# A change to a kernel

A Trainium2 kernel in raw Bass. Each change is traced through the code before it is run; then its result is given, and at the end why.

## The inputs

From the reference program:

~~~python
D_MODEL = 1024
BATCH = 1
SEQ = 256
DEPTH = 2
GRID_W = 64
CTX_LEN = 256
EPS = 1e-6
F32 = jnp.float32
MLA_HEADS = 4
MLA_Q_RANK = 256
MLA_KV_RANK = 128
MLA_NOPE = 64
MLA_ROPE = 32
MLA_V = 64
MLA_QK = MLA_NOPE + MLA_ROPE
Q_BLOCK = 128
ROPE_BASE = 10000.0
HG_HEADS = 4
HG_DK = 64
HG_DV = 64
ML_HEADS = 4
ML_DK = 64
ML_DV = 64
RT_HEADS = 4
RT_DK = 64
RT_DV = 64
CHUNK = 64
N_BRANCH = 4
BRANCH_W = 256
D_FF = 4 * D_MODEL
IN_SIZES = (
    MLA_Q_RANK, MLA_KV_RANK, MLA_ROPE,
    HG_HEADS * HG_DK, HG_HEADS * HG_DV, HG_HEADS * HG_DK, HG_HEADS * HG_DK, HG_HEADS * HG_DV,
    ML_HEADS * ML_DK, ML_HEADS * ML_DK, ML_HEADS * ML_DV, ML_HEADS * ML_DV, 4 * ML_HEADS,
    RT_HEADS * RT_DK, RT_HEADS * RT_DK, RT_HEADS * RT_DV, RT_HEADS * RT_DV,
    N_BRANCH * D_MODEL,
)
IN_WIDTH = sum(IN_SIZES)
kernel_name = 'hybrid_mla_hgrn2_mlstm_retention_dit'
~~~

The reference program's inputs, by name, type and shape:

~~~text
x: float32 [1, 256, 1024]
c: float32 [1, 1024]
ctx: float32 [1, 256, 1024]
c_ctx: float32 [1024]
w_mod: float32 [2, 1024, 6144]
b_mod: float32 [2, 6144]
norm1_g: float32 [2, 1024]
norm2_g: float32 [2, 1024]
w_in: float32 [2, 1024, 7856]
mla_qa_g: float32 [2, 256]
mla_kva_g: float32 [2, 128]
w_uq: float32 [2, 256, 384]
w_ukv: float32 [2, 128, 512]
mla_qn_g: float32 [2, 96]
mla_kn_g: float32 [2, 96]
hg_lb_raw: float32 [2, 256]
hg_norm_g: float32 [2, 64]
ml_gate_b: float32 [2, 16]
ml_norm_g: float32 [2, 64]
rt_decay_logit: float32 [2, 2, 4]
rt_norm_g: float32 [2, 64]
w_branch: float32 [2, 4, 256, 1024]
w_out: float32 [2, 1024, 1024]
w_ff1: float32 [2, 1024, 4096]
w_ff2: float32 [2, 4096, 1024]
~~~

## The kernel

This version passes the check below. Parts that the changes do not touch are left out, as marked.

~~~python
from contextlib import ExitStack
import concourse.bass as bass
from concourse import mybir
ALU = mybir.AluOpType
ACT = mybir.ActivationFunctionType
F32 = mybir.dt.float32
F32R = mybir.dt.float32r
BF16 = mybir.dt.bfloat16
U16 = mybir.dt.uint16
AX_X = mybir.AxisListType.X
P = 128
D = 1024
# ... lines 13 to 16 left out
PADDED = {"H": 128, "X": 128}
T = 512
DEPTH = 2
# ... lines 20 to 25 left out
MERGES = [(l, n, m) for l in range(DEPTH) for n in (2 - 1, 2, 3, 0) for m in range(KD)]
SLOTS = 3
# ... lines 28 to 35 left out
MLA, HG, ML, RT = range(4)
# ... lines 37 to 49 left out
    def at(self, event):
        return self.sem, self.reached.get(event, 1)
def in_turns(columns):
    return columns.rearrange("p (two t) -> p t two", two=2)
def from_turns(columns):
    return columns.rearrange("p (t two) -> p two t", two=2)
def by_halves(columns):
    return columns.rearrange("p (two t) -> p two t", two=2)
def extra(l, stage, i):
# ... lines 59 to 62 left out
    if stage == "in":
        return [("mod", 0, 12 + IN_EXTRA.index(i))] if i in IN_EXTRA else []
# ... lines 65 to 78 left out
           [([2], [3]), ([4, 5], [6, 7])]]
AHEAD = [3, 1]
PARTED = [("in", n) for n in ("hff", "hfb", "hv", "hg", "mq", "mk", "mv", "mo", "rq", "rk", "rv", "rg")]
# ... lines 82 to 90 stand in the diff
    kind, j = part[0], part[-1]
    if kind == "in":
        return j, l, 3 if j in VALUES else 1
    return ("wo", l, 2 * j + 1) if kind == "out" else ("gt", l, part[1], 2 * j + 1)
def before_part(l, part):
    n = PARTED.index(part) - 2
    if n >= 0:
        return part_product(l, PARTED[n])
    return part_product(l - 1, PARTED[n]) if l else None
def next_part(part):
    return PARTED[PARTED.index(part) + 1]
# ... lines 102 to 109 left out
def weight_plan():
    plan = []
    for l in range(DEPTH):
        for n in ("hff", "hfb", "hq", "hv", "hg", "mq", "mk", "mv", "mo", "rq", "rk", "rv", "rg"):
            plan += [("in", l, n)] + extra(l, "in", n)
        plan += gate_blocks(l, HG)
        plan += [("in", l, "kv"), ("in", l, "ql")] + gate_blocks(l, ML, [0]) + [("up", l)]
        plan += gate_blocks(l, ML, [1, 2, 3])
        for n in (RT, MLA):
# ... lines 119 to 133 left out
for _n, _w in (("ident", 128), ("ones", 128), ("upto", 128), ("from", 128), ("rotm", 128),
# ... lines 135 to 141 left out
def build(nc, io, reached):
    with ExitStack() as ctx:
        def sb(name, cols, dt=F32):
            return ctx.enter_context(nc.sbuf_tensor(name, [P, cols], dt))
# ... lines 146 to 155 left out
        SG = sb("SG", 3 * T)[:, :].rearrange("p (a t) -> p a t", a=3)
# ... lines 157 to 172 left out
        with ExitStack() as shared:
            H, OUT, ACC, arena, X, ring, crow = [shared.enter_context(nc.sbuf_tensor(name, [P, units * T + PADDED.get(name, 0)], F32))
                                  for name, units in (("H", KD), ("OUT", 4), ("ACC", KD), ("arena", 45), ("X", KD),
                                                      ("ring", SLOTS * SLOT // T), ("crow", 4))]
        parts = ctx.enter_context(nc.sbuf_tensor("parts", [P, (3 * KD + 4 + 45 + SLOTS * SLOT // T + 4) * T + sum(PADDED.values())], F32R))
        def place_of(i):
            return i * T + sum(PADDED.get(name, 0) for name, first in BEGINS.items() if i >= first)
        whi.append(parts[:, place_of(88):place_of(88) + 4 * T])
        crow = crow[:, :].rearrange("p (s k) -> p s k", s=2)
        X = X[:, PADDED["X"]:].rearrange("p (k t) -> p k t", k=KD)
        H = H[:, PADDED["H"]:].rearrange("p (k t) -> p k t", k=KD)
        ACC = ACC[:, :].rearrange("p (k t) -> p k t", k=KD)
        OUT = OUT[:, :].rearrange("p (n j t) -> p n j t", n=2, j=2)
        PS = [ctx.enter_context(nc.psum_tensor(f"ps{b}", [P, T], F32)) for b in range(ROTATING + 2)]
        def unit(i, n=1):
            return arena[:, i * T:(i + n) * T]
# ... lines 189 to 193 left out
        def tab(name, rows=P):
            a, b = TF[name]
            return tf[0:rows, a:b]
# ... lines 197 to 209 left out
        def home(b):
            return ACC[:, 2:6].rearrange("p k t -> p (k t)") if b == 15 else unit(HOMES[b], 4)
        def part(i, n):
            return parts[:, place_of(i):place_of(i) + n * T]
# ... lines 214 to 230 left out
        MG_W = part(12, 2)[:, 0:KD * 96].rearrange("p (k c) -> p k c", k=KD)
        XR = unit(0, KD).rearrange("p (k t) -> p k t", k=KD)
        def branch_high(n, j):
            return part(20 + BRANCH_HIGH[n][j % 2], 1).rearrange("p (k c) -> p k c", k=2)
        def branch_low(l, n, j):
            return low_of(l, ("gate", n, j))[:, 2048:2560].rearrange("p (k c) -> p k c", k=2)
# ... lines 237 to 245 stand in the diff
            return from_turns(columns)
        def in_order(l, m, columns):
# ... lines 248 to 253 stand in the diff
            a = place_of(73) + (place[part_key(l, part)] % SLOTS) * SLOT
            return parts[:, a:a + SLOT]
# ... lines 256 to 290 left out
        RADF = RTAB[:, 0:1024]
        RADB = RTAB[:, 1024:2048]
# ... lines 293 to 299 stand in the diff
        AKV = unit(24)
        AV = unit(25, 2).rearrange("p (s f) -> p s f", s=4)
        AQ, AK = [unit(i, 3).rearrange("p (b t) -> p b t", b=3) for i in (28, 31)]
        AROPE = unit(28, 6).rearrange("p (x b t) -> p x b t", x=2, b=3)[:, :, 2, 0:LAT]
        ASQ = [[unit(i) for i in units] for units in ((36, 37, 38), (39, 34, 35))]
# ... lines 305 to 338 left out
        s_og = signal("branch_gated")
# ... lines 340 to 403 left out
        def weights(pe, key, cols=None):
# ... lines 405 to 423 left out
        def _(pe):
            turn = [0]
            holder = {}
            def bank(name, fixed=None):
                b = ROTATING + fixed if fixed is not None else turn[0] % ROTATING
                turn[0] += fixed is None
                before = holder.get(b)
                if before is not None and frees:
                    sig, event = frees[before]
                    pe.wait_ge(*signals[sig].at(event))
# ... lines 434 to 444 stand in the diff
                kind, c = part[0], 256
                if kind == "in":
# ... lines 447 to 449 left out
            def parted(key, l, part, j, x_hi, x_lo, n, first=None, m=P, fixed=None):
# ... lines 451 to 453 left out
                for k in range(KD):
# ... lines 455 to 458 left out
                    hi, lo = [in_turns(x[:, k, 0:n]) for x in (x_hi, x_lo)]
# ... lines 460 to 463 left out
            def value_step(l, name, j, k, ps):
# ... lines 465 to 468 left out
                hi, lo = in_turns(w_hi[:, k, :]), in_turns(w_lo[:, k, :])
# ... lines 470 to 485 left out
            def gate_products(l):
# ... lines 487 to 489 left out
                for k in range(KD):
                    for x in (M_HI[l], M_LO[l]):
                        last = pe.matmul(ps[0:96, :], MG_W[:, k, :], in_turns(x[:, k, :]), start=(k == 0 and x is M_HI[l]),
                                         stop=(k == KD - 1 and x is M_LO[l]))
                last.then_inc(*product.up(("mgp", l)))
            def gate_columns(l):
                pe.wait_ge(*s_pa.at(("mgc", l)))
                ps = bank(("mg", l, 0))
                for i in range(4):
                    for r in (FW, BW):
                        last = pe.matmul(ps[r, i * 16:(i + 1) * 16], SG[64:96, 0, i * P + r.start:i * P + r.stop],
# ... lines 501 to 574 left out
            def last_output_tiles(l):
                w_hi, w_lo = split(l, ("out", 3))
                for s in range(2):
                    a = slice(s * LAT, (s + 1) * LAT)
                    for m in (KD - 2, KD - 1):
# ... lines 580 to 582 left out
                        if s and m == KD - 1:
                            half_sum(l, 1, 0)
                        for k in range(KD):
                            if s == 0 and m == KD - 2 and k % 4 == 0:
                                pe.wait_ge(*s_ml.at(("w", l, ("out", 3), k // 4)))
                            hi, lo = [in_turns(x[:, k, a]) for x in (A_HI, A_LO)]
# ... lines 589 to 593 left out
            def half_sum(l, w, s):
                ps = bank(("ss", l, w, s), fixed=s)
                a = slice(s * LAT, (s + 1) * LAT)
                pe.wait_ge(*s_sum.at(("sum", l, w, KD - 2, s)))
                pe.matmul(ps[:, 0:LAT], tab("ones"), ACC[:, 0, a], start=True, stop=False)
                pe.wait_ge(*s_sq.at(("sq", l, w, KD - 1, s)))
                pe.matmul(ps[:, 0:LAT], tab("ones"), ACC[:, KD - 1, a], start=False, stop=True)\
                    .then_inc(*product.up(("ss", l, w, s)))
            def ff_first_halves(l):
                tiles = [(f, j, bank(ff_product(l, f, j))) for f in range(2) for j in range(2)]
                for s in range(2):
                    a = slice(s * LAT, (s + 1) * LAT)
                    for k in range(KD):
                        pe.wait_ge(*s_h.at(("h", l, 1, k, s)))
                        for f, j, ps in tiles:
# ... lines 609 to 611 left out
                            pe.matmul(ps[:, a], w_hi, in_turns(H_HI[:, k, a]), start=(k == 0), stop=False)
                            pe.matmul(ps[:, a], w_lo, in_turns(H_HI[:, k, a]), start=False, stop=False)
                        pe.wait_ge(*s_hl.at(("hl", l, k, s)))
                        for f, j, ps in tiles:
                            w_hi = ff_parts(l, f)[0].rearrange("p (k c) -> p k c", k=KD)[:, k, j * P:(j + 1) * P]
                            last = pe.matmul(ps[:, a], w_hi, in_turns(H_LO[:, k, a]), start=False, stop=(k == KD - 1))
                            if s and k == KD - 1:
                                last.then_inc(*product.up(ff_product(l, f, j)))
                        if s == 0 and k == 2:
                            half_sum(l, 1, 1)
            def norm_sum(l, w):
                n = T if (w == 0 or l == 0) else LAT
                if l == 0 and w == 0:
                    ps = bank(("ss", l, w, 0), fixed=0)
                    pe.wait_ge(*s_sum.at(("sum", l, w, "all")))
                    pe.matmul(ps[:, 0:n], tab("ones"), ACC[:, 0, 0:n], start=True, stop=True)\
# ... lines 628 to 632 left out
                for s, a, ps in sums:
                    pe.matmul(ps[:, 0:LAT], tab("ones"), ACC[:, 0, a], start=True, stop=False)
                for s, a, ps in sums:
                    pe.wait_ge(*s_sq.at(("sq", l, w, KD - 1, s)))
                    pe.matmul(ps[:, 0:LAT], tab("ones"), ACC[:, KD - 1, a], start=False, stop=True)\
                        .then_inc(*product.up(("ss", l, w, s)))
                busy(("norm", l, w), 5)
# ... lines 640 to 647 stand in the diff
                weights(pe, ("gate", l, n, j))
                parted(("gt", l, n, m), l, ("gate", n, j), i, M_HI[l], M_LO[l], T if l == 0 else LAT,
                       fixed=m % 2 if n in (HG, ML) else None)
            def merge(l, n, ms=range(KD), ahead=()):
                nt = T if l == 0 else LAT
                last_round = 1 if l == 0 else 0
                for m in ms:
                    j, i = divmod(m, 2)
                    slot = weights(pe, ("gate", l, n, j))
# ... lines 657 to 668 stand in the diff
                w_hi, w_lo = branch_high(n, j), branch_low(l, n, j)
                x_hi, x_lo = OUT_HI[n], OUT_LO[n]
                key = ("br", l, n, 2 * j + i)
                ps = bank(key)
                c = slice(i * P, (i + 1) * P)
                if i == 0:
                    pe.wait_ge(*s_ml.at(("branch", l, n, j)))
                for k in range(2):
                    if i + j == 0:
                        pe.wait_ge(*s_ml.at(("out", l, n, k)))
                    hi, lo = [in_turns(x[:, k, 0:nt]) for x in (x_hi, x_lo)]
# ... lines 680 to 683 left out
            def branch_turn(n, l, g):
                pe.wait_ge(*s_ov.at(("on", n, l, g)))
                ps = bank(("ot", n, l, g))
                for j in range(2):
                    for i in range(2):
                        last = pe.transpose(ps[:, (2 * j + i) * P:(2 * j + i + 1) * P],
                                            RS[:, g, (2 * i + j) * P:(2 * i + j + 1) * P], tab("ident"))
# ... lines 691 to 790 left out
            def hgrn_values(l):
# ... lines 792 to 795 left out
                for j in range(2):
# ... lines 797 to 812 left out
                    last.then_inc(*product.up(("o", HG, l, j)))
# ... lines 814 to 828 left out
            def mlstm_rows(l):
                pe.wait_ge(*s_lv.at(("before", l, 1, 3)))
# ... lines 831 to 836 left out
            def mlstm_turn(l):
                for r, src in enumerate((GP, FP)):
                    pe.wait_ge(*s_lv.at(("cols", l, r)))
# ... lines 840 to 916 left out
            def retention_values(l, j):
# ... lines 918 to 928 left out
                last.then_inc(*product.up(("o", RT, l, j)))
# ... lines 930 to 1035 left out
            def ff_multiply(l, f):
                nt = T if l == 0 else LAT
                kind, _, b, *half = ff_block(l, f)
                kt, width = (KD, 256) if kind == "ff1" else (16, P)
                w_hi, w_lo = [w.rearrange("p (k c) -> p k c", k=kt) for w in ff_parts(l, f)]
                x_hi, x_lo = (H_HI, H_LO) if kind == "ff1" else (HID_HI, HID_LO)
                for j in range(width // P):
# ... lines 1043 to 1045 left out
                    for k in range(kt):
                        if j == 0 and k % (kt // 2) == 0:
                            pe.wait_ge(*s_wlo.at((l, f, k // (kt // 2))))
# ... lines 1049 to 1155 left out
        def _(sp):
            def load(n):
                key = plan[n]
                if n >= SLOTS and blocks_last:
                    last = blocks_last[plan[n - SLOTS]]
                    before = plan[n - SLOTS]
# ... lines 1162 to 1196 left out
            for n in range(3, len(plan)):
# ... lines 1198 to 1201 left out
                if plan[n][0] == "gate" and plan[n][2:] == (HG, 1):
                    l = plan[n][1]
                    sp.wait_ge(*product.at(("o", HG, l, 1)))
# ... lines 1205 to 1217 left out
                if plan[n][0] == "gate" and plan[n][2:] == (RT, 2):
                    l = plan[n][1]
                    sp.wait_ge(*s_og.at(("og", RT, l, 1)))
# ... lines 1221 to 1224 left out
                    if l == 0:
                        sp.wait_ge(*product.at(("o", RT, 0, 1)))
                        sp.dma_start(unit(13, 4), io["c_rows"]).then_inc(s_crow_late.sem, 16)
                        load_home(16)
                if plan[n][0] == "up":
                    sp.wait_ge(*s_og.at(("og", HG, plan[n][1], 1)))
# ... lines 1231 to 1236 left out
        def _(act):
            def square(l, w, k):
# ... lines 1239 to 1241 left out
                if l > 0 or w > 0:
                    x = (l if w else l - 1, 0 if w else 1, k)
                    if k == KD - 1:
                        for s in range(n // LAT):
                            a = slice(s * LAT, (s + 1) * LAT)
                            act.wait_ge(*s_x.at(("x", *x) if (s + 1) * LAT == n else ("first", *x)))
                            act.activation(ACC[:, k, a], X[:, k, a], ACT.Square, scale=D ** -0.5)\
# ... lines 1249 to 1251 left out
                act.activation(ACC[:, k, 0:n], X[:, k, 0:n], ACT.Square, scale=D ** -0.5)\
                    .then_inc(*s_sq.up(("sq", l, w, k)))
            def root(l, w, s):
# ... lines 1255 to 1257 left out
                act.activation(RS[:, 0, a], ps[:, 0:LAT], ACT.Ln, bias=tab("eps")).then_inc(*s_sq.up(("ln", l, w, s)))
                act.wait_ge(*s_sq.at(("ln", l, w, s)))
                act.activation(RS[:, 0, a], RS[:, 0, a], ACT.Exp, scale=-0.5).then_inc(*s_sq.up(("rt", l, w, s)))
            def norm_halves(l):
                def half_square(k, s):
                    a = slice(s * LAT, (s + 1) * LAT)
                    act.wait_ge(*s_x.at(("x" if s else "first", l, 0, k)))
                    act.activation(ACC[:, k, a], X[:, k, a], ACT.Square, scale=D ** -0.5).then_inc(*s_sq.up(("sq", l, 1, k, s)))
# ... lines 1266 to 1270 left out
                act.preload_act_table_set("natural_log_exp_and_others")
                for k in range(KD - 2):
# ... lines 1273 to 1282 stand in the diff
                half_high(1, 0)
                half_square(KD - 1, 1)
# ... lines 1285 to 1290 left out
            def norm(l, w):
# ... lines 1292 to 1300 left out
                for k in range(KD) if w or l == 0 else [KD - 1]:
# ... lines 1302 to 1304 left out
                    if w == 1 and k in (4, 6):
                        split_high(l, k // 2 - 2)
# ... lines 1307 to 1309 left out
                for s in range(1 if l == 0 and w == 0 else n // LAT):
# ... lines 1311 to 1314 left out
                    act.activation(r, ps[:, 0:a.stop - a.start], ACT.Ln, bias=tab("eps")).then_inc(*s_sq.up(("ln", l, w, s)))
# ... lines 1316 to 1321 left out
                high, raw = (H_HI, NR) if w else (M_HI[l], ACC)
# ... lines 1323 to 1358 left out
            def part_high(l, part):
                before = before_part(l, part) if part in PARTED else None
                if before:
                    act.wait_ge(*product.at(before))
                if (l, part) == (1, PARTED[1]):
# ... lines 1364 to 1366 left out
                a, b = IN_COLS[part[1]] if part[0] == "in" else (0, 256)
                h = KD * (b - a) // 2
# ... lines 1369 to 1375 stand in the diff
                    act.activation(branch_high(n, j), raw[:, 2048:2560].rearrange("p (k c) -> p k c", k=2), ACT.Copy)\
                        .then_inc(*s_mh.up(("branch", l, n, j)))
# ... lines 1378 to 1384 stand in the diff
                for j in range(2 if l == 0 else 1):
                    for d, (rows, t) in enumerate(((FW, BW), (BW, FW))):
# ... lines 1387 to 1396 left out
            def gate_rows(l):
                ps = read(act, ("mgp", l))
                freed(("mgp", l), "projected_scalar", ("mgc", l))
                act.activation(by_halves(SG[0:96, 0, :]), from_turns(ps[0:96, :]), ACT.Copy).then_inc(*s_pa.up(("mgc", l)))
# ... lines 1401 to 1404 left out
            def merged_high(l, ks):
                nt = T if l == 0 else LAT
                for k in ks:
                    act.wait_ge(*s_ma.at(("acc", l, MLA, k)))
                    act.activation(by_halves(A_HI[:, k, inner(l)]), from_turns(ACC[:, k, 0:nt]), ACT.Copy, scale=0.5).then_inc(*s_mh.up(("a", l, k)))
            def split_high(l, f):
                if f == 2:
                    act.wait_ge(*product.at(("wo", l, 5)))
                elif f > 2:
                    act.wait_ge(*product.at(ff_product(l, f - 4 if f == 4 else f - 2)))
                raw = weights(act, ff_block(l, f))
                for x in range(2):
                    a = slice(1024 * x, 1024 * (x + 1))
                    act.activation(ff_parts(l, f)[0][:, a], raw[:, a], ACT.Copy).then_inc(*s_whi.up((l, f, x)))
# ... lines 1419 to 1430 left out
            def evac(l, name, j):
                nt = T if l == 0 else LAT
                key = (name, l, j)
                if name in ("hff", "hfb"):
                    ps = read(act, key)
                    keys, r = (EARLY, FW) if name == "hff" else (LATE, BW)
                    for i in range(2):
                        src = from_turns(ps[64 * i:64 * i + 64, :])
                        act.activation(by_halves(keys[r, 2 * j + i, :]), src, ACT.Sigmoid, scale=-1.0)
                        last = act.activation(by_halves(FT[r, 2 * j + i, :]), src, ACT.Sigmoid)
# ... lines 1441 to 1484 left out
            def branch_features(n, l):
# ... lines 1486 to 1494 left out
                for j in range(2):
                    ps = read(act, ("os", n, l, j))
                    freed(("os", n, l, j), "branch_raw", ("oln", n, l, j))
                    act.activation(RS[:, j, 0:nt], ps[:, 0:nt], ACT.Ln, bias=tab("eps")).then_inc(*s_oa.up(("oln", n, l, j)))
# ... lines 1499 to 1512 left out
            def gate(l, n, m):
# ... lines 1514 to 1517 left out
                if i >= 3:
                    before = MERGES[i - 3]
                    act.wait_ge(*(s_mv.at(("mp", *before)) if before[1] == HG else s_ma.at(("acc", *before))))
                act.activation(SG[:, i % 3, 0:nt], ps[:, 0:nt], ACT.Tanh, scale=0.5).then_inc(*s_sg.up(("sg", l, n, m)))
# ... lines 1522 to 1550 left out
            def mlstm(l):
# ... lines 1552 to 1557 left out
                for h in range(HEADS):
# ... lines 1559 to 1562 left out
                    merge(l, HG, HG_FILL[h])
# ... lines 1564 to 1576 left out
            def mla_keys(l):
                act.wait_ge(*s_og.at(("og", HG, l, 1)))
                ps = read(act, ("kv", l, 0))
                act.activation(by_halves(AKV), from_turns(ps[:, :]), ACT.Copy).then_inc(*s_aa.up(("kvc", l)))
                freed(("kv", l, 0), "mla_scalar", ("kvsq", l))
                act.activation(by_halves(SQ[:, 0, :]), from_turns(ps[:, :]), ACT.Square).then_inc(*s_aa.up(("kvsq", l)))
            def mla_latents(l):
                nt = T if l == 0 else LAT
                last_round = 1 if l == 0 else 0
                for j in range(2):
                    ps = read(act, ("ql", l, j))
                    act.activation(by_halves(AQL[:, j, 0:nt]), from_turns(ps[:, 0:nt]), ACT.Copy).then_inc(*s_aa.up(("qlc", l, j)))
                    if j:
                        act.wait_ge(*product.at(("ot", ML, l, 0)))
# ... lines 1591 to 1597 stand in the diff
                freed(("kvs", l), "mla_scalar", ("kvrt", l))
                act.activation(aroot[:, 0:4], ps[:, 0:4], ACT.Sqrt, bias=tab("eps"), scale=1.0 / 128)\
                    .then_inc(*s_aa.up(("kvrt", l)))
                ps = read(act, ("qls", l))
                freed(("qls", l), "mla_scalar", ("qlrt", l))
                act.activation(aroot[:, 4:4 + nt // P], ps[:, 0:nt // P], ACT.Sqrt, bias=tab("eps"), scale=1.0 / 256)\
# ... lines 1604 to 1606 left out
            def mla_head_norms(l):
# ... lines 1608 to 1622 left out
                for x in range(2):
# ... lines 1624 to 1627 left out
                    act.activation(r, ps[:, 0:n], ACT.Ln, bias=tab("eps")).then_inc(*s_aa.up(("hln", l, x)))
# ... lines 1629 to 1659 left out
            for l in range(DEPTH):
# ... lines 1661 to 1717 left out
                for t, (before, after) in enumerate(RT_FILL[l]):
# ... lines 1719 to 1726 left out
                    if not after:
                        gate(l, MLA, 1)
# ... lines 1729 to 1734 left out
                out_high(MLA, l)
                if l == 0:
                    gate(l, MLA, 2)
                merge(l, MLA, range(2 if l == 0 else 0, KD), ahead=[2] if l == 0 else [])
                merged_high(l, [KD - 2, KD - 1])
                norm(l, 1)
                split_high(l, 2)
                for f in range(FF_STEPS):
# ... lines 1743 to 1748 left out
                    if 0 < f and f + 2 < FF_STEPS:
                        split_high(l, f + 2)
# ... lines 1751 to 1755 left out
        def _(dve):
            def half_residual(l, m, s):
# ... lines 1758 to 1761 left out
                dve.scalar_tensor_tensor(out=by_halves(X[:, m, a]), in0=from_turns(ps[:, 0:LAT]), scalar=modv[:, l, 16 + m, s:s + 1],
                                         in1=by_halves(XR[:, m, a]), op0=ALU.mult, op1=ALU.add)\
                    .then_inc(*s_x.up(("x" if s else "first", l, 0, m)))
            def half_sum(l, s):
                a = slice(s * LAT, (s + 1) * LAT)
                k = KD - 2
                dve.wait_ge(*s_sq.at(("sq", l, 1, k, s)))
                dve.wait_ge(*s_sum.at(("sum", l, 1, k - 1)))
                dve.tensor_tensor(ACC[:, 0, a], ACC[:, 0, a], ACC[:, k, a], ALU.add).then_inc(*s_sum.up(("sum", l, 1, k, s)))
            def norm_halves(l):
# ... lines 1772 to 1781 left out
                                             in1=H_HI[:, k, a], op0=ALU.add, op1=ALU.subtract)\
                        .then_inc(*s_hl.up(("hl", l, k, s)))
# ... lines 1784 to 1797 stand in the diff
                for k in range(1, KD):
                    half_norm(k, 1)
                    half_low(k - 1, 1)
                half_low(KD - 1, 1)
            def norm(l, w):
# ... lines 1803 to 1806 left out
                if l == 0 and w == 0:
                    for k in range(1, KD, 2):
                        dve.wait_ge(*s_sq.at(("sq", l, w, k)))
                        dve.tensor_tensor(ACC[:, k - 1, :], ACC[:, k - 1, :], ACC[:, k, :], ALU.add)\
                            .then_inc(*s_sum.up(("sum", l, w, k)))
                        if k > 1:
                            dve.wait_ge(*s_sum.at(("sum", l, w, k)))
                            event = ("sum", l, w, "all" if k == KD - 1 else k - 1)
                            dve.tensor_tensor(ACC[:, 0, :], ACC[:, 0, :], ACC[:, k - 1, :], ALU.add).then_inc(*s_sum.up(event))
# ... lines 1816 to 1825 left out
                raw = NR if w else ACC
# ... lines 1827 to 1848 left out
            def input_low(l, w, k):
                n = T if (w == 0 or l == 0) else LAT
                raw, high, low = (NR, H_HI, H_LO) if w else (ACC, M_HI[l], M_LO[l])
# ... lines 1852 to 1861 left out
            def sum_square(l, w, k):
# ... lines 1863 to 1866 left out
                dve.tensor_tensor(ACC[:, 0, 0:n], ACC[:, 0, 0:n], ACC[:, k, 0:n], ALU.add)\
                    .then_inc(*s_sum.up(("sum", l, w, k)))
            def part_low(l, part, halves=range(2)):
# ... lines 1870 to 1873 left out
                h = KD * (b - a) // 2
                for x in halves:
# ... lines 1876 to 1882 stand in the diff
                                      branch_high(n, j), ALU.subtract).then_inc(*s_ml.up(("branch", l, n, j)))
            def out_low(n, l):
                nt = T if l == 0 else LAT
                for j in range(2):
                    dve.wait_ge(*s_mh.at(("out", l, n, j)))
                    dve.tensor_tensor(OUT_LO[n][:, j, 0:nt], OUT[:, n % 2, j, 0:nt], OUT_HI[n][:, j, 0:nt], ALU.subtract)\
                        .then_inc(*s_ml.up(("out", l, n, j)))
# ... lines 1890 to 1896 left out
            def merged_low(l, ks):
                nt = T if l == 0 else LAT
                for k in ks:
                    dve.wait_ge(*s_mh.at(("a", l, k)))
                    dve.scalar_tensor_tensor(out=by_halves(A_LO[:, k, inner(l)]), in0=from_turns(ACC[:, k, 0:nt]), scalar=0.5,
# ... lines 1902 to 1912 stand in the diff
                new_last[ff_block(l, f)] = ff_product(l, f) if f == 2 else (l, f, 1)
            def hidden(l, m):
# ... lines 1915 to 1917 left out
                dve.tensor_tensor(in_order(l, m, HID_LO[:, m % 16, inner(l)]), turned(l, m, SG[:, m % 3, 0:nt]),
                                  in_order(l, m, HID_HI[:, m % 16, inner(l)]), ALU.subtract)\
                    .then_inc(*s_f2.up(("hid", l, m)))
            def first_modulation(i):
# ... lines 1922 to 1925 left out
                dve.tensor_tensor(m, ps[:, 0:8].rearrange("p (j x s) -> p j x s", j=2, x=2),
                                  b.unsqueeze(3).broadcast_to([P, 2, 2, 2]), ALU.add).then_inc(*s_mod.up(("first", i)))
                dve.wait_ge(*s_mod.at(("first", i)))
                k = slice(2 * i, 2 * i + 2)
                dve.scalar_tensor_tensor(out=coefv[:, 0, 0, k], in0=modv[:, 0, 8 + 2 * i:10 + 2 * i, :], scalar=1.0,
                                         in1=prm(0, "g1")[:, k].unsqueeze(2).broadcast_to([P, 2, 2]),
# ... lines 1932 to 2081 left out
                dve.tensor_tensor(F_AT[2 * L], f[:, :, :, 0], f[:, :, :, 1], ALU.mult).then_inc(*s_hd.up(("gate", l, 2 * L)))
# ... lines 2083 to 2097 left out
            def branch_features(n, l):
                nt = T if l == 0 else LAT
                gain = prm(l, {HG: "hgn", RT: "rtn"}[n])
                gate, name = {HG: (HGT, "hg"), RT: (RG, "rg")}[n]
# ... lines 2102 to 2107 left out
                if n == HG:
                    part_low(l, ("gate", n, 0))
                for j in range(2):
                    dve.wait_ge(*s_ov.at(("on", n, l, j)))
                    dve.wait_ge(*s_pa.at((name, l, 1)))
                    dve.tensor_tensor(OUT[:, n % 2, j, 0:nt], RS[:, j, 0:nt], gate[:, j, 0:nt], ALU.mult)\
                        .then_inc(*s_og.up(("og", n, l, j)))
                out_low(n, l)
            def branch_tokens(l):
# ... lines 2117 to 2121 left out
                for g in rounds:
# ... lines 2123 to 2127 left out
                    dve.tensor_tensor(RS[:, g, :].rearrange("p (x f) -> p x f", f=HD),
                                      src.rearrange("p (x f) -> p x f", f=HD),
                                      r.unsqueeze(2).broadcast_to([P, 8, HD]), ALU.mult)\
                        .then_inc(*s_ov.up(("on", ML, l, g)))
                part_low(l, ("gate", ML, 0))
                for g in rounds:
                    a = slice(g * LAT, (g + 1) * LAT)
                    dve.wait_ge(*s_pa.at(("mo", l, 1)))
                    ps = read(dve, ("ot", ML, l, g))
                    freed(("ot", ML, l, g), "branch_gated", ("og", ML, l, g))
                    for j in range(2):
# ... lines 2139 to 2144 stand in the diff
                    if m % 2 == 0 and parts:
                        part_low(l, next_part(("gate", n, m // 2)))
# ... lines 2147 to 2154 stand in the diff
                        merged_low(l, [m - 2])
            def mlstm_gates(l):
                g = gates.rearrange("p s (d x h) -> p s d x h", d=2, x=2)
# ... lines 2158 to 2167 left out
                for d, seq in ((0, (2, 3, 0, 1)), (1, (3, 2, 1, 0))):
                    dve.wait_ge(*s_lv.at(("logf", l)))
                    last = dve.tensor_copy(lbefore[:, seq[1], d, :], logf[:, seq[0], d, :])
                    for i in (1, 2):
                        last.then_inc(*s_lv.up(("before", l, d, i)))
                        dve.wait_ge(*s_lv.at(("before", l, d, i)))
                        last = dve.tensor_tensor(lbefore[:, seq[i + 1], d, :], lbefore[:, seq[i], d, :],
                                                 logf[:, seq[i], d, :], ALU.add)
                    last.then_inc(*s_lv.up(("before", l, d, 3)))
            def mlstm_columns(l):
                g = gates.rearrange("p s (d x h) -> p s d x h", d=2, x=2)
                ps = read(dve, ("lF", l))
                freed(("lF", l), "mlstm_vector", ("cols", l, 0))
# ... lines 2181 to 2183 left out
                dve.tensor_copy(fp, f).then_inc(*s_lv.up(("cols", l, 1)))
                dve.tensor_tensor(gp, g[:, :, :, 0, :], f, ALU.subtract).then_inc(*s_lv.up(("cols", l, 0)))
# ... lines 2186 to 2204 left out
            def mlstm(l):
                nt = T if l == 0 else LAT
                nb = 6 if l == 0 else 4
                for h in range(HEADS):
# ... lines 2209 to 2228 left out
                    merge(l, HG, HG_FILL[h])
                mlstm_out(l, HEADS - 1)
            def mlstm_out(l, h):
                n = 4 if l == 0 else 2
                for d in range(2):
# ... lines 2234 to 2252 left out
                    dve.tensor_tensor(out, o[:, :, 0:HD], t.unsqueeze(2).broadcast_to([P, n, HD]), ALU.mult)\
# ... lines 2254 to 2263 left out
                        .then_inc(*s_rv.up(("lgam", l)))
            def retention_turn(l):
                for x, src in enumerate((RQ, RK)):
# ... lines 2267 to 2273 stand in the diff
                    dve.tensor_tensor(v, v, RCOS.unsqueeze(1).broadcast_to([P, 2, LAT]), ALU.mult)\
                        .then_inc(*s_rv.up(("cos", l, x)))
                    dve.wait_ge(*s_rv.at(("cos", l, x)))
                    dve.tensor_tensor(v, v, tmp, ALU.add).then_inc(*s_rv.up(("rot", l, x)))
                    dve.wait_ge(*s_rv.at(("rot", l, x)))
            def retention_probs(l, j):
                for b in range(3 if l == 0 else 2):
                    for h in (2 * j, 2 * j + 1):
# ... lines 2282 to 2285 left out
                        dve.scalar_tensor_tensor(out=RPTS[h][b], in0=ps[:, :], scalar=HD ** -0.5,
# ... lines 2287 to 2347 left out
                merge(l, ML, [3, 4])
            def mla_turn(l):
# ... lines 2350 to 2356 stand in the diff
                    .then_inc(*s_av.up(("cos", l)))
                dve.wait_ge(*s_av.at(("cos", l)))
                dve.tensor_tensor(AROPE, AROPE, tmp, ALU.add).then_inc(*s_av.up(("rope", l)))
# ... lines 2360 to 2369 left out
            def residual(l, product_key, event):
# ... lines 2371 to 2375 left out
                for s in range(nt // LAT):
# ... lines 2377 to 2379 left out
                    out, before = X[:, m, a], x[:, m, a]
                    value = from_turns(ps[:, 0:nt])
                    if l == 0:
                        value = value[:, s]
                    else:
                        out, before = by_halves(out), by_halves(before)
                    last = dve.scalar_tensor_tensor(out=out, in0=value, scalar=modv[:, l, 16 + 24 * w + m, s:s + 1],
                                                    in1=before, op0=ALU.mult, op1=ALU.add)
# ... lines 2388 to 2396 left out
            for l in range(DEPTH):
# ... lines 2398 to 2457 left out
                branch_features(HG, l)
# ... lines 2459 to 2461 left out
                merge(l, HG, [0, 1])
# ... lines 2463 to 2470 left out
                part_low(l, next_part(("gate", RT, 0)))
                branch_features(RT, l)
                for pair in range(2):
                    mla_max(l, 0, pair)
                merge(l, RT, [0, 1], parts=False)
                for t, (before, after) in enumerate(RT_FILL[l]):
                    merge(l, RT, before)
                    if not before:
                        part_low(l, next_part(("gate", MLA, 0)))
# ... lines 2480 to 2483 left out
                    merge(l, RT, after)
# ... lines 2485 to 2489 left out
                for j in range(2):
                    dve.wait_ge(*product.at(("ao", l, last_tile)))
                    dve.wait_ge(*s_oa.at(("rb", l, j)))
                    freed(("o", MLA, l, j), "branch_gated", ("og", MLA, l, j))
                    dve.tensor_tensor(OUT[:, MLA % 2, j, 0:nt], PS[ROTATING + j][:, 0:nt], RS[:, j, 0:nt], ALU.mult)\
                        .then_inc(*s_og.up(("og", MLA, l, j)))
                out_low(MLA, l)
                for m in range(KD):
                    merge(l, MLA, [m], parts=l > 0 or m > 0)
# ... lines 2499 to 2501 left out
                for m in range(KD if l else KD - 2):
# ... lines 2503 to 2511 left out
                    if m == 4:
                        split_low(l, 0)
# ... lines 2514 to 2520 stand in the diff
                for f in range(FF_STEPS):
                    kind, _, b, *half = ff_block(l, f)
# ... lines 2523 to 2526 left out
                    if 0 < f and f + 2 < FF_STEPS:
                        split_low(l, f + 2)
# ... lines 2529 to 2542 left out
        def _(pool):
            def merge(l, n, ms=range(KD)):
                nt = T if l == 0 else LAT
                for m in ms:
                    pool.wait_ge(*s_mv.at(("mp", l, n, m)))
                    before = MERGES[MERGES.index((l, n, m)) - KD]
                    if before[1] != HG:
                        pool.wait_ge(*s_ma.at(("acc", *before)))
                    pool.tensor_tensor(ACC[:, m, 0:nt], ACC[:, m, 0:nt], SG[:, MERGES.index((l, n, m)) % 3, 0:nt], ALU.add)\
                        .then_inc(*s_ma.up(("acc", l, n, m)))
            def hidden(l, m):
# ... lines 2554 to 2558 left out
                pool.tensor_tensor(SG[:, m % 3, 0:nt], r, r, ALU.mult).then_inc(*s_fp.up(("sq", l, m)))
# ... lines 2560 to 2602 left out
def tables():
# ... lines 2604 to 2617 left out
    def turn(m, start, half):
# ... lines 2619 to 2650 left out
def kernel(x, c, ctx, c_ctx, w_mod, b_mod, norm1_g, norm2_g, w_in, mla_qa_g, mla_kva_g, w_uq, w_ukv,
# ... lines 2652 to 2674 left out
    for l in range(DEPTH):
# ... lines 2676 to 2679 left out
        def cols(v):
# ... lines 2681 to 2735 left out
~~~

## The check

Each version is built for the chip and then run in the instruction-level simulator with its race detector on. The run must end, and the outputs must be finite and agree with the reference within bounds. A version can fail by a data race, a semaphore race, a deadlock, NaN or inf, wrong values, a read of memory that it has not written, or a refusal by the build. The simulator fills memory that was never written with NaN and refuses most reads of bytes that still belong to an earlier tile.

## Change 1, to the kernel above

~~~diff
--- before.py
+++ after.py
@@ -82,9 +82,11 @@
 PARTED += [("gate", HG, j) for j in range(4)] + [("in", "kv"), ("in", "ql")]
 PARTED += [("gate", n, j) for n in (ML, RT, MLA) for j in range(4)] + [("out", b) for b in range(4)]
 VALUES = ("hv", "mv", "rv")
-OUT_HIGH = {HG: 13, RT: 8, MLA: 17}
-BRANCH_HIGH = {HG: (15, 26), RT: (10, 11), MLA: (10, 11)}
+OUT_HIGH = {HG: 13, ML: 19, RT: 8, MLA: 17}
+BRANCH_HIGH = {HG: (15, 26), ML: (21, 44), RT: (10, 11), MLA: (10, 11)}
 FF_STEPS = 4 * KD
+def in_parts(l, n):
+    return n != ML or l == 0
 def part_key(l, part):
     return (part[0], l) + part[1:]
 def part_product(l, part):
@@ -237,9 +239,6 @@
         def branch_before(n, j):
             i = PARTED.index(("gate", n, j)) - 2
             before = PARTED[i]
-            return before[1:] if before[0] == "gate" and before[1] in OUT_HIGH else None
-        OUT_HI = {n: part(20 + i, 2).rearrange("p (j t) -> p j t", j=2) for n, i in OUT_HIGH.items()}
-        OUT_LO = {n: part(8 + 2 * (n % 2), 2).rearrange("p (j t) -> p j t", j=2) for n in OUT_HIGH}
         def turned(l, m, columns):
             if l == 0 and m < 4:
                 return columns.rearrange("p (s t two) -> p s two t", s=2, two=2)
@@ -248,6 +247,9 @@
             if l == 0 and m < 4:
                 return columns.rearrange("p (s two t) -> p s two t", s=2, two=2)
             return by_halves(columns)
+            return before[1:] if before[0] == "gate" else None
+        OUT_HI = {n: part(20 + i, 2).rearrange("p (j t) -> p j t", j=2) for n, i in OUT_HIGH.items()}
+        OUT_LO = {n: part(8 + 2 * (n % 2), 2).rearrange("p (j t) -> p j t", j=2) for n in OUT_HIGH}
         def high_of(part):
             return HQ_HI if part == ("in", "hq") else whi[PARTED.index(part) % 2]
         def low_of(l, part):
@@ -293,7 +295,7 @@
         RCOS, RSIN = RTAB[:, 2048:2304], RTAB[:, 2304:2560]
         RD = [unit(i, 2) for i in (13, 15, 40, 42)]
         RDB = unit(17, 2)
-        RPTS = [[unit(i) for i in units] for units in ((17, 18, 19), (20, 21, 22), (36, 37, 38), (23, 24, 39))]
+        RPTS = [[unit(i) for i in units] for units in ((8, 9, 12), (17, 18, 22), (36, 37, 38), (23, 24, 39))]
         QL_SQ = [SQ[:, 1, :], RS[:, 0, :]]
         ACOS, ASIN = unit(27)[:, 0:LAT], unit(27)[:, LAT:T]
         AQL = unit(22, 2).rearrange("p (j t) -> p j t", j=2)
@@ -434,11 +436,10 @@
                 holder[b] = name
                 new_banks[name] = b
                 return PS[b]
-            def dense(name, w, cols, rhs, kt, n, m=P, turn=False):
+            def dense(name, w, cols, rhs, kt, n, m=P):
                 ps = bank(name)
                 for k in range(kt):
-                    x = rhs[:, k, 0:n]
-                    last = pe.matmul(ps[0:m, 0:n], w[:, k, cols:cols + m], in_turns(x) if turn else x,
+                    last = pe.matmul(ps[0:m, 0:n], w[:, k, cols:cols + m], rhs[:, k, 0:n],
                                      start=(k == 0), stop=(k == kt - 1))
                 last.then_inc(*product.up(name))
             def split(l, part):
@@ -640,8 +641,7 @@
             def spread(key, columns, nt, m=P):
                 ps = bank(key)
                 for s in range(nt):
-                    last = pe.matmul(ps[0:m, s * P:(s + 1) * P], columns[:, s:s + 1].broadcast_to([P, m]),
-                                     tab("ident"), start=True, stop=True)
+                    last = pe.transpose(ps[0:m, s * P:(s + 1) * P], columns[:, s:s + 1].broadcast_to([P, m]), tab("ident"))
                 last.then_inc(*product.up(key))
             def gate(l, n, m):
                 j, i = divmod(m, 2)
@@ -657,12 +657,12 @@
                     wb = slot[:, 2048:2560].rearrange("p (k c) -> p k c", k=2)
                     if (n, m) not in ahead:
                         gate(l, n, m)
-                    if n in OUT_HIGH:
+                    if in_parts(l, n):
                         branch_parted(l, n, j, i, nt)
                     else:
                         if m == 0:
                             pe.wait_ge(*s_og.at(("og", n, l, last_round)))
-                        dense(("br", l, n, m), wb, i * P, OUT[:, n % 2], 2, nt, turn=True)
+                        dense(("br", l, n, m), wb, i * P, OUT[:, n % 2], 2, nt)
                     if i:
                         new_last[("gate", l, n, j)] = ("br", l, n, m)
             def branch_parted(l, n, j, i, nt):
@@ -1273,10 +1273,11 @@
                     if k in (0, 2, 4):
                         part_high(l, ("out", 1 + k // 2))
                     square(l, 1, k)
-                    if k in (4, 5):
-                        split_high(l, k - 4)
+                    if k == 4:
+                        split_high(l, 0)
                 half_square(KD - 2, 0)
                 half_square(KD - 1, 0)
+                split_high(l, 1)
                 root(l, 1, 0)
                 half_square(KD - 2, 1)
                 half_high(0, 0)
@@ -1369,7 +1370,7 @@
                 for x in range(2):
                     act.activation(hi[:, h * x:h * (x + 1)], raw[:, h * x:h * (x + 1)], ACT.Copy)\
                         .then_inc(*s_mh.up(("w", l, part, x)))
-                if part[0] == "gate" and part[1] in OUT_HIGH:
+                if part[0] == "gate" and in_parts(l, part[1]):
                     n, j = part[1:]
                     if branch_before(n, j):
                         act.wait_ge(*product.at(("br", l, branch_before(n, j)[0], 2 * branch_before(n, j)[1] + 1)))
@@ -1378,7 +1379,7 @@
             def out_high(n, l):
                 nt = T if l == 0 else LAT
                 for j in range(2):
-                    act.wait_ge(*s_og.at(("og", n, l, j)))
+                    act.wait_ge(*s_og.at(("og", n, l, 1 if n == ML else j)))
                     act.activation(OUT_HI[n][:, j, 0:nt], OUT[:, n % 2, j, 0:nt], ACT.Copy).then_inc(*s_mh.up(("out", l, n, j)))
             def hgrn_halves(l):
                 act.wait_ge(*s_hp.at(("pt", l, 32, 1, 1 - l)))
@@ -1591,7 +1592,10 @@
                     freed(("ql", l, j), "mla_scalar", ("qlsq", l, j))
                     act.activation(by_halves(QL_SQ[j][:, 0:nt]), from_turns(ps[:, 0:nt]), ACT.Square).then_inc(*s_aa.up(("qlsq", l, j)))
                 retention_decay(l, 1)
-                act.wait_ge(*s_og.at(("og", ML, l, last_round)))
+                if in_parts(l, ML):
+                    out_high(ML, l)
+                else:
+                    act.wait_ge(*s_og.at(("og", ML, l, last_round)))
                 gate(l, ML, 0)
                 act.preload_act_table(ACT.Sqrt)
                 ps = read(act, ("kvs", l))
@@ -1784,14 +1788,17 @@
                 half_residual(l, KD - 2, 0)
                 half_sum(l, 0)
                 half_residual(l, KD - 1, 0)
+                split_low(l, 1, [0])
                 half_residual(l, KD - 2, 1)
                 half_norm(0, 0)
-                half_sum(l, 1)
                 half_norm(1, 0)
                 half_residual(l, KD - 1, 1)
+                half_sum(l, 1)
                 for k in range(2, KD):
                     half_low(k - 2, 0)
                     half_norm(k, 0)
+                    if k == 3:
+                        split_low(l, 1, [1])
                 half_low(KD - 2, 0)
                 half_low(KD - 1, 0)
                 half_norm(0, 1)
@@ -1876,7 +1883,7 @@
                     c = slice(h * x, h * (x + 1))
                     dve.wait_ge(*s_mh.at(("w", l, part, x)))
                     dve.tensor_tensor(lo[:, c], raw[:, c], hi[:, c], ALU.subtract).then_inc(*s_ml.up(("w", l, part, x)))
-                if part[0] == "gate" and part[1] in OUT_HIGH:
+                if part[0] == "gate" and in_parts(l, part[1]):
                     n, j = part[1:]
                     dve.wait_ge(*s_mh.at(("branch", l, n, j)))
                     dve.tensor_tensor(branch_low(l, n, j), raw[:, 2048:2560].rearrange("p (k c) -> p k c", k=2),
@@ -1902,11 +1909,11 @@
                                              in1=by_halves(A_HI[:, k, inner(l)]),
                                              op0=ALU.mult, op1=ALU.subtract)\
                         .then_inc(*s_ml.up(("a", l, k)))
-            def split_low(l, f):
+            def split_low(l, f, xs=range(2)):
                 i = place[ff_block(l, f)]
                 raw = ring[:, (i % SLOTS) * SLOT:(i % SLOTS + 1) * SLOT]
                 hi, lo = ff_parts(l, f)
-                for x in range(2):
+                for x in xs:
                     a = slice(1024 * x, 1024 * (x + 1))
                     dve.wait_ge(*s_whi.at((l, f, x)))
                     dve.tensor_tensor(lo[:, a], raw[:, a], hi[:, a], ALU.subtract).then_inc(*s_wlo.up((l, f, x)))
@@ -2139,6 +2146,8 @@
                         last = dve.scalar_tensor_tensor(out=OUT[:, ML % 2, j, a], in0=ps[:, j * 256:(j + 1) * 256],
                                                         scalar=prm(l, "mln"), in1=LO[:, j, a], op0=ALU.mult, op1=ALU.mult)
                     last.then_inc(*s_og.up(("og", ML, l, g)))
+                if in_parts(l, ML):
+                    out_low(ML, l)
             def merge(l, n, ms=range(KD), parts=True):
                 nt = T if l == 0 else LAT
                 for m in ms:
@@ -2147,8 +2156,10 @@
                     dve.wait_ge(*s_sg.at(("sg", l, n, m)))
                     ps = read(dve, ("br", l, n, m))
                     freed(("br", l, n, m), "merge_product", ("mp", l, n, m))
-                    g = SG[:, MERGES.index((l, n, m)) % 3, 0:nt]
-                    dve.scalar_tensor_tensor(out=ACC[:, m, 0:nt] if n == HG else g, in0=g, scalar=1.0, in1=ps[:, 0:nt],
+                    g, branch = SG[:, MERGES.index((l, n, m)) % 3, 0:nt], ps[:, 0:nt]
+                    if not in_parts(l, n):
+                        g, branch = from_turns(g), by_halves(branch)
+                    dve.scalar_tensor_tensor(out=ACC[:, m, 0:nt] if n == HG else g, in0=g, scalar=1.0, in1=branch,
                                              op0=ALU.add, op1=ALU.mult)\
                         .then_inc(*s_mv.up(("mp", l, n, m)))
                     if n == MLA and m >= 2:
@@ -2267,7 +2278,7 @@
                     ps = read(dve, ("rr", l, x))
                     freed(("rr", l, x), "retention_vector", ("sin", l, x))
                     dve.wait_ge(s_rtab.sem, 16 * (l + 1))
-                    tmp = unit(20).rearrange("p (j t) -> p j t", j=2)
+                    tmp = unit(34).rearrange("p (j t) -> p j t", j=2)
                     v = src[:, :, 0:LAT]
                     dve.tensor_tensor(tmp, ps[:, :].rearrange("p (j t) -> p j t", j=2),
                                       RSIN.unsqueeze(1).broadcast_to([P, 2, LAT]), ALU.mult).then_inc(*s_rv.up(("sin", l, x)))
@@ -2350,7 +2361,7 @@
                 ps = read(dve, ("ar", l))
                 freed(("ar", l), "mla_vector", ("sin", l))
                 dve.wait_ge(s_atab.sem, 16 * (l + 1))
-                tmp = unit(44).rearrange("p (x t) -> p x t", x=2)
+                tmp = unit(35).rearrange("p (x t) -> p x t", x=2)
                 dve.tensor_tensor(tmp, ps[:, :].rearrange("p (x t) -> p x t", x=2),
                                   ASIN.unsqueeze(1).broadcast_to([P, 2, LAT]), ALU.mult).then_inc(*s_av.up(("sin", l)))
                 dve.tensor_tensor(AROPE, AROPE, ACOS.unsqueeze(1).broadcast_to([P, 2, LAT]), ALU.mult)\
@@ -2514,7 +2525,6 @@
                     if m == KD - 1:
                         split_low(l, 1)
                 if l == 0:
-                    split_low(l, 1)
                     sum_square(l, 1, KD - 3)
                 norm(l, 1)
                 split_low(l, 2)
~~~

### Trace

1. The diff in order.
 - `OUT_HIGH` and `BRANCH_HIGH` gain ML entries (arena units 19-20, 21, 44), and `in_parts` is new.
 - Three lines after `before = PARTED[i]`, the return of `branch_before` and the definitions of `OUT_HI` and `OUT_LO`, reappear after the return of `in_order`, the first without its `OUT_HIGH` test.
 - `RPTS[0]` becomes (8, 9, 12) and `RPTS[1]` becomes (17, 18, 22).
 - `dense` loses `turn`.
 - `spread` uses `pe.transpose`.
 - PE `merge` tests `in_parts`.
 - ACT `norm_halves` moves `split_high(l, 1)`.
 - `part_high` tests `in_parts`.
 - `out_high` waits round 1 for ML.
 - `mla_latents` calls `out_high(ML)`.
 - DVE `norm_halves` splits `split_low(l, 1)` and moves `half_sum(l, 1)`.
 - `part_low` tests `in_parts`, and `split_low` takes `xs`.
 - `branch_tokens` adds `out_low(ML)`.
 - DVE `merge` views g and the bank differently when not in parts.
 - The rotation temporaries move to units 34 and 35.
 - A `split_low(l, 1)` goes.

2. `in_parts`: for l=0 it is true for all n; for l=1 it is false only for ML. PE, ACT and DVE all use the same test, so the split `br` for ML exists only at l=0. In that layer `branch_parted` waits `s_ml.at(("branch", l, n, j))` and `("out", l, n, k)`. ACT raises `s_mh` and DVE raises `s_ml` for both. Names match.

3. `branch_before`, read as Python. After the change its body is `i = PARTED.index(("gate", n, j)) - 2`, `before = PARTED[i]`, and next comes `def turned` at the outer indentation. The function therefore has no return and yields None. The line `return before[1:] if before[0] == "gate" else None` now follows `return by_halves(columns)` inside `in_order`, so it is never reached. `OUT_HI` and `OUT_LO` are still defined in `build`, after the functions and before any use, so the build raises no NameError.

4. Consequence in `part_high`: `if branch_before(n, j): act.wait_ge(*product.at(("br", l, ..., 2 * ... + 1)))` never runs. That wait held ACT's write of `branch_high(n, j)` until the second `br` product of the part two back had finished reading. Before the change it ran for HG, RT and MLA.

5. Buffers. `branch_high(n, j)` is `part(20 + BRANCH_HIGH[n][j % 2], 1)`. For MLA: j=0 is unit 10, j=1 unit 11, j=2 unit 10 again, j=3 unit 11. RT uses units 10 and 11 as well. So MLA 2 overwrites bytes that `("br", l, MLA, 0)` and `("br", l, MLA, 1)` read, and MLA 0 overwrites those of RT 2.

6. Does another wait close it? `part_high` still waits `product.at(before_part)`. For MLA 2 the part two back is MLA 0, which gives `("gt", l, MLA, 1)`. In PE `merge` the gate product is followed by `branch_parted`, so the gt of m=1 comes before the br of m=1. Reaching that gt does not show that br 1 is over.

7. Could a later gate on ACT cover it? In the ordinary steady state PE issues gt(2j-1), br(2j-1), gt(2j). If ACT has read gt(2j) first, PE's in-order matmul completion (the Trainium skill, TensorE page) shows br(2j-1) done. ACT's `merge` body is left out, so its order of gate and part is not visible. The printed MLA case at l=0 is different: ACT runs `gate(l, MLA, 1)`, `out_high(MLA, l)`, `gate(l, MLA, 2)`, then `merge(l, MLA, range(2, KD), ahead=[2])`. PE's `if (n, m) not in ahead` likewise takes certain gate products early. With gt 2 taken ahead, ACT at m=2 has no newer gate to wait on before making part 2.

8. At that point br 0 still waits for `s_ml.at(("out", 0, MLA, k))`, a DVE subtraction after `out_high`. ACT has already passed `out_high`. It needs only gt 1, gt 2 and the ring load of MLA 2, then two copies for the halves and the copy into unit 10. Nothing printed orders this behind br 1.

9. Does the ring load close it? The load of plan[n] waits for the last use of plan[n-3], as `plan[n - SLOTS]` says with `SLOTS = 3`. MLA 0 is at most two gate blocks before MLA 2, so with adjacent blocks the load is tied to RT 3. The extras between blocks are left out. SG reuse goes by `MERGES[i - 3]`: for m=2 that is the last RT merge, for m=3 it is br 0, and neither is br 1.

10. DVE side. `part_low` writes `branch_low(l, n, j)` after `s_mh` "branch". In DVE `merge`, m=2 follows the read of br 1 in program order, so `branch_low` is closed there. The ACT write of `branch_high` has no such partner.

11. ML l=1 values. `dense` now leaves bank columns in (two t) order, while SG is in (t two) order. `from_turns(g)` gives [P, 2, 128] and `by_halves(branch)` gives [P, 2, 128] with equal indices. The product lands in SG's order, as before. This closes.

12. `spread`: the old product was columnsᵀ·ident, and a transpose of the [P, m] broadcast gives the same [m, P] in fp32. This closes on values.

13. ML at l=0: `OUT_LO[ML]` is part(8, 2), which is OUT's own storage for n % 2 = 0. DVE waits `s_mh` "out" per j before subtracting in place, and `out_high` waits og round 1, the last at l=0. This closes.

14. `norm_halves`: `split_low(l, 1, [0])` needs `s_whi(l, 1, 0)`. ACT raises it after `half_square(KD-1, 0)`, which needs DVE's earlier `half_residual(l, KD-1, 0)`. No cycle. `half_sum(l, 1)` after the last residual still precedes `half_norm(2, 0)`. PE needs that sum after its k=2 step, whose H column does not depend on PE's sum for s=1. No cycle there either.

15. `RPTS[0]` in units 8 and 9 shares with `OUT_HI[RT]`, which is written after og RT, itself after the o RT products. Unit 22 against AQL, and units 34 and 35 against ASQ, depend on lines left out.

16. Weighing: the certain fact is the lost wait of step 3. Its effect is an ACT write of `branch_high` unordered with PE reads of the same bytes, clearest at l=0 for MLA 2. No new wait can never be met, and shapes are legal. The race detector should report it before any output is compared.

Verdict before the run: it fails with a data race (chance of passing: 6 in 100).

### Result

The version failed with a data race.

~~~text
RaceCondition: Single-core race (core 0)
WRITE(parts) without proper synchronization with prior op READ(parts) which is PE instruction #2114, but this WRITE is only synchronized with PE instructions through #2112.
Prior Instruction I-2531 :  PE Matmult out=[dt.float32@ps2_set:[[512, 128], [1, 512]]] in=[dt.float32r@parts_set+4224:[[47360, 128], [1, 256], [256, 2]], dt.float32r@parts_set+33024:[[47360, 128], [1, 128]]] start_tensor_calc=False stop_tensor_calc=False tile_size=(128, 128) tile_position=(0, 0) 
Current Instruction I-11292 : ACT Activation out=[dt.float32r@parts_set+32896:[[47360, 128], [1, 512]]] in=[dt.float32@ring_set+7168:[[7680, 128], [1, 512]], 0, 1, 0] func=ActivationFunctionType.Copy  update:S[mixer_high]++1
~~~

## Trying a fix

Steps 3 and 4 found it. Write offset 32896 is `place_of(64)`, so unit 44; with the read's 33024 in its first 256 columns, an odd ML part overwrites an odd ML product's weights, likely ML 3 over ML 1. `branch_before` needs its stranded return.

~~~diff
--- before.py
+++ after.py
@@ -240,4 +240,5 @@
             i = PARTED.index(("gate", n, j)) - 2
             before = PARTED[i]
+            return before[1:] if before[0] == "gate" else None
         def turned(l, m, columns):
             if l == 0 and m < 4:
@@ -248,5 +249,4 @@
                 return columns.rearrange("p (s two t) -> p s two t", s=2, two=2)
             return by_halves(columns)
-            return before[1:] if before[0] == "gate" else None
         OUT_HI = {n: part(20 + i, 2).rearrange("p (j t) -> p j t", j=2) for n, i in OUT_HIGH.items()}
         OUT_LO = {n: part(8 + 2 * (n % 2), 2).rearrange("p (j t) -> p j t", j=2) for n in OUT_HIGH}
~~~

With the return back, ML 3 waits for product `("br", l, ML, 3)` before its ACT copy, and the other gate parts regain their waits. RT 0 and RT 1 now also wait for ML products, which PE issues right after the gate products already awaited, so a deadlock is unlikely. The remaining risk is a second fault in storage moved by the change, such as units 19 to 22, 34, 35 and 44, whose other users are partly left out. Chance of passing: 88 in 100.

The patched version passed the check.

The run confirms that the rejoined function removes the reported race and that no second fault shows in the simulator; the patched version was not run on a chip. The patch cures the fault and keeps the whole change. It gives up a little freedom: RT 0 and RT 1 also wait for ML products, which at l=0 read other `branch_high` units and at l=1 read none. Naming ML 1 as the overwritten part rested on reading `PARTED` and the unit parity, and was marked likely.

## Why change 1 failed

A Python statement placed after a `return` at the same level never runs, and a function that ends without a `return` yields None. Before the change the return stood inside `branch_before`, and `part_high` waited for the branch product two parts back before it rewrote the same unit. The wait from `before_part` cannot stand in for it: it is for the gate product, which PE issues before the branch product of the same m.

A chip is at risk too: the Trainium skill's architecture overview calls unsynchronised concurrent access to the same memory a real hazard, and ACT could change weights PE has yet to read.

The trace in hindsight. The verdict before the run was right. Step 3 decided it: the function "has no return and yields None", and step 4 named the wait that goes with it. Both hold. The pair differs: steps 5 to 8 follow MLA 2 in unit 10, while the message names an ML pair in unit 44, by the same mechanism. Step 16's "clearest at l=0 for MLA 2" was a guess; no run shows that pair.

Steps 7, 8 and 9 rested on left-out lines of ACT `merge` and of the ring load. The result settles, for the ML pair, that no other wait orders the write. Step 15 left units 22, 34 and 35 open. The patched version keeps them and passed, as it does the edits of steps 11 to 14.

To carry over. When a diff moves lines between neighbouring nested functions, read each function whole again. If one can now return None, list every wait its result guards and see which buffer reuse loses its order.
